# A change to a kernel

A Trainium2 kernel in raw Bass. Each change is traced through the code before it is run; then its result is given, and at the end why.

## The inputs

From the reference program:

~~~python
D_MODEL = 1024
BATCH = 1
SEQ = 1024
DEPTH = 1
N_MIXERS = 2
EPS = 1e-6
ATT_Q_HEADS = 16
ATT_KV_HEADS = 4
ATT_GROUP = ATT_Q_HEADS // ATT_KV_HEADS
ATT_HEAD_DIM = 64
WINDOW = 128
ATT_BLOCK = 128
REL_BUCKETS = 32
REL_MAX_DIST = 128
RET_HEADS = 4
RET_QK_DIM = D_MODEL // RET_HEADS
RET_V_DIM = 2 * RET_QK_DIM
RET_CHUNK = 128
ROPE_BASE = 10000.0
FFN_HIDDEN = -(-8 * D_MODEL // (3 * 256)) * 256
CHUNK = 64
N_MOD = 6
M_HEADS = 4
M_QK_DIM = 128
M_V_DIM = 256
M_QK_WIDTH = M_HEADS * M_QK_DIM
M_V_WIDTH = M_HEADS * M_V_DIM
CONV_WIDTH = 4
A_HEADS = 8
Q_LORA = 384
KV_LORA = 256
QK_NOPE = 128
QK_ROPE = 64
V_HEAD = 128
A_V_WIDTH = A_HEADS * V_HEAD
ROPE_THETA = 10000.0
Q_BLOCK = 128
N_BRANCHES = 2
IN_SIZES = (M_QK_WIDTH, M_QK_WIDTH, M_V_WIDTH, M_V_WIDTH, M_HEADS, M_HEADS,
            Q_LORA, KV_LORA, QK_ROPE, N_BRANCHES * D_MODEL)
D_IN = sum(IN_SIZES)
IN_SPLIT_POINTS = tuple(sum(IN_SIZES[:i + 1]) for i in range(len(IN_SIZES) - 1))
N_GROUPS = 4
def setup_inputs(seed=0):
    out = dict(first_inputs(seed))
    for name, value in second_inputs(seed + 1).items():
        if name != "x":
            out[name + "_2"] = value
    return out
def setup_inputs(seed=0):
    import zlib
    import numpy as np
    out = dict(_drawn_inputs(seed))
    spreads = {}
    factors = {'att_sink': 64.0,
     'mix_norm_pre': 3.931,
     'mix_norm_post': 2.864,
     'ffn_norm_pre': 2.675,
     'ffn_norm_post': 3.423,
     'mod_b_2': 3.458,
     'norm1_g_2': 8.0,
     'conv_b_2': 8.0,
     'igate_b_2': 64.0,
     'fgate_b_2': 7.545,
     'q_norm_g_2': 8.0,
     'kv_norm_g_2': 8.0,
     'w_uq_2': 3.751,
     'norm2_g_2': 5.39,
     'b_group_2': 7.762,
     'b_router_2': 8.0,
     'final_norm_g_2': 7.517}
    for name, (base, spread) in spreads.items():
        noise = np.random.default_rng([zlib.crc32(name.encode()), seed]).standard_normal(out[name].shape)
        drawn = base * np.exp(spread * noise) if base else spread * noise
        out[name] = __import__('jax').numpy.asarray(drawn.astype(out[name].dtype))
    for name, factor in factors.items():
        out[name] = (out[name] * factor).astype(out[name].dtype)
    return out
~~~

## The kernel

This version passes the check below. Parts that the changes do not touch are left out, as marked.

~~~python
from contextlib import ExitStack
import numpy as np
import concourse.bass as bass
from concourse import mybir
F32 = mybir.dt.float32
F32R = mybir.dt.float32r
I32 = mybir.dt.int32
U32 = mybir.dt.uint32
ACT = mybir.ActivationFunctionType
ALU = mybir.AluOpType
AX = mybir.AxisListType
P = 128
D = 1024
KD = D // P
S = 1024
NB = S // P
HALF = 512
EPS = 1e-6
FFN = 2816
KF = FFN // P
KIB = 1024
BASE = 16512
X_AT = BASE
A_AT = X_AT + 32 * KIB
B_AT = A_AT + 64 * KIB
W_AT = B_AT + 64 * KIB
C_AT = W_AT + 24 * KIB
FREE_AT = C_AT + 4 * KIB
# ... lines 29 to 43 left out
    def place(self, name, shape, dt, at):
        return self.nc.alloc_sbuf_tensor_at(name, shape, dt, offset=at)
    def sem(self, name):
        s = self.nc.alloc_semaphore(name=name)
        self.sems.append(s)
        return s
# ... lines 50 to 53 left out
    def weights(self, name, kw, raw_at=None):
        at = W_AT if raw_at else W_AT + 8 * kw
        raw = self.place(name + "_w_raw", [P, 2, kw], F32, raw_at or W_AT)
        hi = self.place(name + "_w_hi", [P, 2, kw], F32R, at)
        lo = self.place(name + "_w_lo", [P, 2, kw], F32R, at + 8 * kw)
# ... lines 59 to 64 left out
    def __init__(self, chip, name, w_dram, kw, hi, lo, raw=None):
        self.chip, self.w_dram, self.hi, self.lo = chip, w_dram, hi, lo
        self.raw = chip.place(name + "_first_raw", [P, kw], F32, FREE_AT + 5 * KIB)[:] if raw is None else raw
        self.arrived, self.hi_made = chip.sem(name + "_arrived"), chip.sem(name + "_first_hi")
# ... lines 69 to 80 left out
    EARLY = 6
    def __init__(self, chip, name, w_dram, w, halves, early=EARLY):
        self.early = early
        self.nc, self.w_dram, self.halves = chip.nc, w_dram, halves
        self.raw, self.hi, self.lo = (t[:, 0, :] for t in w)
        self.arrived, self.hi_made, self.lo_made = (chip.sem(f"{name}_next_{x}") for x in ("arrived", "hi_made", "lo_made"))
    def on_sp(self, sp):
        sp.dma_start(self.raw, self.w_dram[0, :, :]).then_inc(self.arrived, 16)
    def on_act(self, act):
        self.halves.round(range(0, 1))
        act.wait_ge(self.arrived, 16)
        self.nc.scalar.copy(self.hi, self.raw).then_inc(self.hi_made, 1)
        self.halves.round(range(1, self.early))
# ... lines 94 to 100 left out
    def __init__(self, chip, name, w_dram, cond_at, mod_at, places, cols=384, slots=1):
        self.chip, self.w_dram, self.cond_at, self.mod_at, self.COLS, self.slots = chip, w_dram, cond_at, mod_at, cols, slots
# ... lines 103 to 108 left out
        self.w_in = [chip.sem(f"{name}_w_in{u}") for u in range(slots)]
# ... lines 110 to 118 left out
        for w, part in zip(self.w, (slice(0, cut), slice(cut, KD * self.COLS))):
# ... lines 120 to 169 left out
    root, done = (chip.sem(f"{name}_{s}") for s in ("root", "done"))
    sums = chip.psum[:, bank:bank + n // HALF, :].rearrange("p h t -> p (h t)")
# ... lines 172 to 175 left out
    def on_act(act):
        act.wait_ge(summed, 1)
        nc.scalar.activation(out[:], sums, ACT.Sqrt, scale=1.0 / width, bias=chip.eps[:, 0:1]).then_inc(root, 1)
    return on_dve, on_act
def norm_modulate(chip, name, xs, n_k, n, load_x=None, update=None, gain=None, scale_col=None, shift_col=None,
# ... lines 181 to 183 left out
    ring = [chip.place(f"{name}_ring{u}", [P, n], F32, W_AT + 4 * u * KIB) for u in range(4)]
    tt = [chip.place(f"{name}_t{u}", [P, n], F32, at) for u, at in
          enumerate((FREE_AT + 5 * KIB, FREE_AT + 9 * KIB, W_AT + 16 * KIB, W_AT + 20 * KIB))]
    rstd = chip.place(f"{name}_rstd", [P, n], F32, FREE_AT)
    coef = chip.place(name + "_coef", [P, KD], F32, FREE_AT + 13 * KIB + 128)
    q = {s: chip.sem(f"{name}_{s}") for s in ("x_sent", "coef", "square", "paired", "used", "summed", "t", "full_a", "full_d",
                                               "hi", "lo")}
    x_in = [chip.sem(f"{name}_x_in{u}") for u in range(4)]
# ... lines 192 to 194 left out
        y_summed, x_new = chip.sem(name + "_y_summed"), chip.sem(name + "_x_new")
# ... lines 196 to 205 left out
        engine.tensor_tensor(lo[:, k, :], full(k), hi[:, k, :].bitcast(F32), ALU.subtract).then_inc(q["lo"], 1)
# ... lines 207 to 210 left out
    with nc.Block() as block:
# ... lines 212 to 270 left out
        def _(dve):
# ... lines 272 to 305 left out
            for k in range(n_k + 2):
                if k < n_k:
# ... lines 308 to 311 left out
                    if k % 2 == 1:
                        dve.wait_ge(q["t"], n_t)
                        free_ring(dve, k)
                        if scale_col is not None:
# ... lines 316 to 318 left out
                            nc.vector.tensor_scalar(full(k), tt[k % 4][:], coef[:, k:k + 1], None, ALU.mult).then_inc(q["full_d"], 1)
                if whole is None and 2 <= k and k - 2 < n_k:
# ... lines 321 to 334 stand in the diff
    two_early = halves is not None and halves.splits
    own_first = two_early and halves.pair
    second_early = halves is not None and halves.between is not None
    def sums(u):
        return chip.psum[:, 2 * u:2 * u + nh, :].rearrange("p h t -> p (h t)")
    n_pairs = (n_m + 1) // 2
    tail = chunks * (n_m - 2 * (n_pairs - 1))
    def pairs(engine, body, unroll=False):
# ... lines 343 to 352 left out
    with nc.Block() as block:
        @block.sync
        def _(sp):
            if ready:
                sp.sem_inc(w_in[0], 16)
            if "sp" in start:
                start["sp"](sp)
            def load(s, slot):
                sp.wait_ge(hi_made, s + 1)
                sp.wait_ge(lo_made, s + 1)
                sp.dma_start(w_raw[:, slot, :], w_dram[ds(s), :, :].rearrange("m p n -> p (m n)")).then_inc(w_in[slot], 16)
            def body(j, is_last, steps):
                for v in range(steps):
                    load(per * j + v, v % 2)
# ... lines 367 to 385 stand in the diff
                pairs(sp, body)
            if ahead:
                ahead.end_sp(sp)
            if following:
                sp.wait_ge(hi_made, per * (n_pairs - 1) + tail + 1)
                sp.wait_ge(lo_made, per * (n_pairs - 1) + tail + 1)
                following.on_sp(sp)
# ... lines 393 to 395 left out
        def _(act):
# ... lines 397 to 402 stand in the diff
            else:
                if not ready:
                    split(0, 0, 16)
                if halves:
                    halves.on_act(act, (lambda: split(1, 1, 16)) if second_early else None)
# ... lines 408 to 423 left out
            if ahead:
                act.wait_ge(lo_made, per * (n_pairs - 1) + tail + 2)
# ... lines 426 to 429 left out
        def _(pool):
            if "pool" in start:
                start["pool"](pool)
            def body(j, is_last, steps, first=False):
                for v in range(steps):
# ... lines 435 to 442 left out
                    for part in range(parts):
                        cols = slice(part * width, (part + 1) * width)
                        last = nc.gpsimd.tensor_tensor(w_lo[:, v % 2, cols], w_raw[:, v % 2, cols], w_hi[:, v % 2, cols].bitcast(F32),
# ... lines 446 to 480 left out
        def _(pe):
# ... lines 482 to 486 left out
            def body(j, is_last, steps, first=False):
                for v in range(steps):
# ... lines 489 to 501 left out
                    mm.then_inc(used, 1)
# ... lines 503 to 511 left out
            elif halves:
                body(0, False, per, first=True)
                with pe.Fori(1, n_pairs - 1) as j:
                    body(j, False, per)
                body(n_pairs - 1, True, tail)
            else:
                pairs(pe, body, unroll)
            if "pe" in end:
                end["pe"](pe)
# ... lines 521 to 527 stand in the diff
    squared, added, copied, coef_made = (chip.sem(f"{name}_{x}") for x in ("squared", "added", "copied", "coef_made"))
    x_in = chip.sem(name + "_x_in")
# ... lines 530 to 536 left out
    def end_dve(dve):
        dve.wait_ge(squared, KD + 1)
        dve.wait_ge(added, KD + 1)
# ... lines 540 to 551 left out
    def on_pe(pe, j, u):
        if beside:
            beside.on_pe(pe, j, u)
        if other:
            other.on_pe(pe, 2 * j + u)
    def end_sp(sp):
# ... lines 558 to 567 stand in the diff
        act.wait_ge(used, done)
        act.wait_ge(added, 2 * j + u + 1)
        nc.scalar.activation(sq[u][:], sums, ACT.Square).then_inc(squared, 1)
        if gate_col is None:
            nc.scalar.copy(tile_of(y, 2 * j + u), sums).then_inc(copied, 1)
        elif spill is None:
            nc.scalar.activation(tile_of(y, 2 * j + u), sums, ACT.Identity, scale=coef[:, ds(2 * j + u)]).then_inc(copied, 1)
        else:
            if j >= 1:
                act.wait_ge(y_sent[u], 16 * j)
            nc.scalar.activation(y_ring[u][:], sums, ACT.Identity, scale=coef[:, ds(2 * j + u)]).then_inc(copied, 1)
            act.wait_ge(copied, 2 * j + u + 3)
            act.dma_start(spill[2 * j + u, :, :], y_ring[u][:]).then_inc(y_sent[u], 16)
        if other:
            other.on_act(act, 2 * j + u)
    def start_dve(dve):
        if gate_col is not None:
            nc.vector.tensor_tensor(coef[:], chip.mod[:, gate_col:gate_col + KD], post_gain, ALU.mult).then_inc(coef_made, 1)
        nc.vector.memset(acc[:], 0.0).then_inc(added, 1)
        nc.vector.memset(sq[1][:], 0.0).then_inc(squared, 1)
    def on_dve(dve, j, u, sums, used, done):
        if beside:
            beside.on_dve(nc.vector, j, u)
        if following and 2 * j + u == KD - 1:
            following.on_dve(dve)
        dve.wait_ge(squared, 2 * j + u + 1)
        dve.wait_ge(added, 2 * j + u + 1)
        nc.vector.tensor_tensor(acc[:], acc[:], sq[1 - u][:], ALU.add).then_inc(added, 1)
        if other:
# ... lines 597 to 608 stand in the diff
        self.chip, self.nc, self.w_dram, self.y, self.y_acc, self.x_dram = chip, chip.nc, w_dram, y, y_acc, x_dram
        self.g_dram, self.m2_dram, self.s0_dram = g_dram, m2_dram, s0_dram
        place = chip.place
# ... lines 612 to 625 left out
        self.sum = {f"sum{n + 1}": place(f"fi_sum{n + 1}", [P, HALF], F32, A_AT + (48 + 2 * n) * KIB) for n in range(4)}
        def two(name, at, step=2):
            return [place(f"fi_{name}{u}", [P, HALF], F32, at + step * u * KIB) for u in range(2)]
        self.m2_out, self.s0_out = two("m2_out", FREE_AT), two("s0_out", FREE_AT + 14 * KIB)
        self.m2 = two("m2", FREE_AT + 12 * KIB)
# ... lines 631 to 636 stand in the diff
        self.coef = place("fi_coef", [P, 2, KD], F32, FREE_AT + 18 * KIB)
        self.sq = two("sq", B_AT + 60 * KIB)
        self.sq_sum = place("fi_sq_sum", [P, HALF], F32, B_AT + 58 * KIB)
        self.w_out = w_out
        self.out_raw = place("fi_out_raw", [P, KF // 2 * P], F32, A_AT + 56 * KIB)
        self.w_out_dram = w_out_dram
# ... lines 643 to 648 left out
        self.g_sent = [[chip.sem(f"fi_g{h}_sent{u}") for u in range(2)] for h in range(2)]
    def x(self, k, half):
        return self.chip.x[:, k, half * HALF:(half + 1) * HALF]
# ... lines 652 to 671 left out
    def on_sp(self, sp, early):
# ... lines 673 to 675 left out
        def load(j):
            sp.dma_start(self.raw[j % 2][:].rearrange("p m a n -> p m (a n)"),
                         self.w_dram[2 * j:2 * j + 2, :, :].rearrange("m p n -> p m n")).then_inc(self.raw_in[j % 2], 16)
# ... lines 679 to 684 left out
        def store(h, j):
            sp.wait_ge(q[("g0_made", "g1_made")[h]], j + 1)
            sp.dma_start(self.g_dram[h, j, :, :], self.g[h][j % 2][:]).then_inc(self.g_sent[h][j % 2], 16)
# ... lines 688 to 723 left out
        q, chip, mm_ = self.q, self.chip, self.nc.tensor.matmul
        def product(name, j, rows=False):
# ... lines 726 to 783 left out
        q, nc, chip = self.q, self.nc, self.chip
# ... lines 785 to 908 left out
    def on_dve(self, dve, early):
        q, v, chip = self.q, self.nc.vector, self.chip
# ... lines 911 to 931 left out
            v.tensor_tensor(self.x(k, half), self.x(k, half), self.t[k % 2][:], ALU.add).then_inc(q["x_new"], 1)
# ... lines 933 to 935 left out
            v.tensor_tensor(self.t[k % 2][:], self.x(k, half), self.rstd[:], ALU.mult).then_inc(q["t_made"], 1)
# ... lines 937 to 1020 left out
                    v.tensor_tensor(self.sq_sum[:], self.sq_sum[:], self.sq[k % 2][:], ALU.add).then_inc(q["added"], 1)
# ... lines 1022 to 1034 left out
        for j in range(KF):
            u, more = j % 2, j + 1 < KF
# ... lines 1037 to 1073 left out
            if j >= 2:
                dve.wait_ge(self.g_sent[1][u], 16 * (j // 2))
            v.tensor_tensor(self.g[1][u][:], self.w[u][:], self.u[u][:], ALU.mult).then_inc(q["g1_made"], 1)
            self.ended(dve, "up_b", j)
            dve.wait_ge(q["u3"], j + 1)
# ... lines 1079 to 1095 stand in the diff
            def _(sp):
                store = self.on_sp(sp, early)
# ... lines 1098 to 1106 stand in the diff
            @block.scalar
            def _(act):
                self.on_act(act, early)
# ... lines 1110 to 1112 left out
class LoadTiles:
    def __init__(self, tiles, free, until):
        self.tiles, self.free, self.until = tiles, free, until
    def on_act(self, act, m):
        if 1 <= m <= len(self.tiles.tiles):
            self.tiles.load(act, lambda: act.wait_ge(self.free, self.until), (m - 1,))
# ... lines 1119 to 1122 left out
class UpdateAndNorm:
    def __init__(self, chip, acc, y_dram, gain, scale_col, shift_col, x_dram):
        self.chip, self.acc, self.y_dram, self.gain, self.scale_col, self.shift_col, self.x_dram = \
# ... lines 1126 to 1196 stand in the diff
        elif m == 6:
            dve.wait_ge(self.inverted, 1)
# ... lines 1199 to 1205 stand in the diff
                                self.chip.mod[:, self.shift_col + k:self.shift_col + k + 1], ALU.mult, ALU.add)
    def on_pe(self, pe, m):
# ... lines 1208 to 1210 left out
        elif m == 5:
            pe.wait_ge(self.added, 7)
            self.chip.nc.tensor.matmul(self.chip.psum[:, 5, :], self.chip.ones[:], self.sum[:], start=True, stop=True)\
                .then_inc(self.summed, 1)
class LastNorm:
    splits = True
    pair = True
    between = None
    FIRST = (4, 5, 6, 7, 0, 1, 2, 3)
    def __init__(self, chip, y, y_acc, gain, scale_col, shift_col, hi, lo, x_dram):
        self.chip, self.y, self.y_acc, self.gain, self.scale_col, self.shift_col = chip, y, y_acc, gain, scale_col, shift_col
        self.hi, self.lo, self.x_dram = hi, lo, x_dram
        self.rstd_y = chip.place("ln_rstd_y", [P, HALF], F32, FREE_AT)
        self.rstd = chip.place("ln_rstd", [P, HALF], F32, FREE_AT + 2 * KIB)
# ... lines 1225 to 1232 left out
    def x(self, k, half=1):
        return self.chip.x[:, k, half * HALF:(half + 1) * HALF]
    def part(self, t, k, half):
        return t[:, k, half * HALF:(half + 1) * HALF]
    def first_pair(self, pe, w_hi, w_lo, hi, lo, w_lo_made, used):
        chip, mm_ = self.chip, self.chip.nc.tensor.matmul
# ... lines 1239 to 1245 left out
        def early(steps):
# ... lines 1247 to 1262 left out
    def on_act(self, act, split):
        chip = self.chip
        def early(steps):
# ... lines 1266 to 1292 left out
    def on_dve(self, dve, split_first):
        chip, v = self.chip, self.chip.nc.vector
        def early(steps):
# ... lines 1296 to 1315 left out
        v.reciprocal(self.rstd[:], self.rstd[:]).then_inc(self.inverted, 1)
        early(range(6, KD))
        dve.wait_ge(self.inverted, 2)
        dve.wait_ge(self.coef_made, 1)
        dve.wait_ge(self.x_new, KD)
        for k in range(KD + 1):
            if k < KD:
                if k >= 2:
                    dve.wait_ge(self.full_made, k - 1)
                v.tensor_tensor(self.t[k % 2][:], self.x(k), self.rstd[:], ALU.mult).then_inc(self.t_made, 1)
# ... lines 1326 to 1330 left out
def ffn(chip, w_in_dram, w_out_dram, mod_w_dram, att_y, att_acc, y_dram, x_dram, g_dram, m2_dram, s0_dram):
    w_out = chip.weights_in_turns("ffo", KF // 2 * P, A_AT + 16 * KIB)
    g = [chip.place(f"ff{h}_g", [P, KF, 2, HALF], F32R, A_AT + 32 * KIB) for h in range(2)]
    acc = [chip.place(f"ff{h}_yacc", [P, HALF], F32, FREE_AT + (14 + 2 * h) * KIB) for h in range(2)]
    y = chip.place("ff1_y", [P, KD, HALF], F32, A_AT)
# ... lines 1336 to 1344 stand in the diff
    def later(half):
# ... lines 1346 to 1359 stand in the diff
BAND = 3 * P
BIG = -8.0e30
def token_major(chip, pe, a_hi, a_lo, w_hi, w_lo, n_k, width, before, summed, bank=0):
# ... lines 1363 to 1371 left out
class BandWeights:
    KW = KD * P
    TILES = 3 * 4
    def __init__(self, chip, w_dram):
        self.nc, self.w_dram = chip.nc, w_dram
        self.raw = chip.place("ba_raw", [P, 2, self.KW], F32, B_AT + 24 * KIB)
        self.hi = [chip.place(f"ba_w_hi{u}", [P, self.KW], F32R, W_AT + 8 * u * KIB) for u in range(2)]
        self.lo = [chip.place(f"ba_w_lo{u}", [P, self.KW], F32R, W_AT + (16 + 4 * u) * KIB) for u in range(2)]
        self.w_in = [chip.sem(f"ba_w_in{u}") for u in range(2)]
        self.hi_made, self.lo_made = chip.sem("ba_hi_made"), chip.sem("ba_lo_made")
    def load(self, sp, s):
        if s >= 2:
            sp.wait_ge(self.lo_made, s - 1)
        sp.dma_start(self.raw[:, s % 2, :], self.w_dram[s, :, :]).then_inc(self.w_in[s % 2], 16)
# ... lines 1386 to 1392 left out
def opening(chip, A, h_hi, h_lo, v, bias, bias_table_dram, weights):
# ... lines 1394 to 1399 left out
    ring = [chip.place(f"op_sq{u}", [P, S], F32, B_AT + (32 + 4 * u) * KIB) for u in range(4)]
    full = [chip.place(f"op_full{u}", [P, S], F32, FREE_AT + 4 * u * KIB) for u in range(2)]
    rstd = chip.place("op_rstd", [P, S], F32, FREE_AT + 8 * KIB)
# ... lines 1403 to 1420 left out
    x_in, sc_in, sh_in = ([chip.sem(f"op_{n}_in{u}") for u in range(4)] for n in ("x", "sc", "sh"))
# ... lines 1422 to 1611 left out
def band_attention(chip, weights, sink_dram, h_hi, h_lo, bias, v, y, ahead):
# ... lines 1613 to 1637 left out
        lo, hi = max(0, n - 1), min(NB, n + 2)
# ... lines 1639 to 1650 left out
    with nc.Block() as block:
# ... lines 1652 to 1751 left out
        def _(pe):
# ... lines 1753 to 1765 left out
            def scores(j):
# ... lines 1767 to 1771 left out
                for i in range(2):
                    rows = slice(i * DH, (i + 1) * DH)
# ... lines 1774 to 1809 left out
class Halves:
    splits = False
    def __init__(self, chip, name, y, hi, lo, n_k, slot=0, first=0, between=None):
        self.between = between
        self.nc, self.y, self.hi, self.lo, self.n_k, self.slot, self.first = chip.nc, y, hi, lo, n_k, slot, first
        self.hi_made, self.lo_made = chip.sem(name + "_hi_made"), chip.sem(name + "_lo_made")
# ... lines 1816 to 1823 left out
    def on_act(self, act, second=None):
        if second:
            self.round(range(self.first, self.between))
            second()
            self.round(range(self.between, self.n_k))
        else:
            self.round(range(self.first, self.n_k))
# ... lines 1831 to 1835 left out
class LateHalves(Halves):
    def __init__(self, chip, name, y, hi, lo, n_k, steps, y_made, slot):
        super().__init__(chip, name, y, hi, lo, n_k, slot, between=5)
        self.steps, self.y_made = steps, y_made
    def on_act(self, act, second=None):
        for k in range(self.n_k):
            if k == self.between:
                second()
                act.wait_ge(self.y_made, 4 * XH + 1)
            self.nc.scalar.copy(self.hi[:, k, :], self.y[:, k, :]).then_inc(self.hi_made, 1)
    def on_dve(self, dve):
        for step in self.steps:
# ... lines 1848 to 1854 stand in the diff
        self.whole = [chip.place(f"{name}_raw{n}", [P, len(tiles), HALF], F32, at) for n, (tiles, at) in enumerate(groups)]
# ... lines 1856 to 1861 stand in the diff
        wait()
        for n in groups:
            tiles = self.tiles[n]
            for k in tiles[-2:]:
                engine.wait_ge(self.sent[k % 2], 16 * (k // 2) + 16)
# ... lines 1867 to 1873 stand in the diff
            dve.wait_ge(self.hi_made, k + 1)
            self.nc.vector.tensor_tensor(self.lo[:, k, :], self.raw(k), self.hi[:, k, :].bitcast(F32),
# ... lines 1876 to 1879 left out
def latents(chip, A, h_hi, h_lo, lat, ckv_hi, ckv_lo, key_hi, key_lo, table, sums, weights, halves, kept):
    nc = chip.nc
    KEY, GATES, CQ = KV_K, KV_K + 1, KV_K + 2
    raw_at = B_AT + 40 * KIB
    sq = {0: chip.place("lat_sq0", [P, S], F32, B_AT + 8 * KIB), 1: chip.place("lat_sq1", [P, S], F32, B_AT + 12 * KIB),
          CQ: sums[0], CQ + 1: chip.place("lat_sq3", [P, S], F32, B_AT + 20 * KIB), CQ + 2: sums[1]}
    rstd = chip.place("ckv_rstd", [P, S], F32, B_AT + 48 * KIB)
# ... lines 1887 to 1891 left out
    def start_act(act):
        act.sem_inc(q["copied"], 2)
        act.dma_start(table[:], A["rope"]).then_inc(q["loaded"], 16)
        act.dma_start(fold[:], A["fold"]).then_inc(q["loaded"], 16)
        weights.load_v(act)
        act.wait_ge(halves.early_lo, KD)
        act.wait_ge(halves.lo_made, KD)
        act.dma_start(kept.dram, h_lo[:].bitcast(F32)).then_inc(kept.sent, 16)
    def on_act(act, j, u, sums, used, done):
# ... lines 1901 to 1964 left out
    def __init__(self, chip, tile):
        self.tile = tile
        self.dram = chip.nc.dram_tensor("h2_lo_kept", [P, KD, S], F32).ap()
        self.sent, self.back = chip.sem("kept_sent"), chip.sem("kept_back")
    def load(self, sp, first, end):
        sp.dma_start(self.tile[:, first:end, :].bitcast(F32), self.dram[:, first:end, :]).then_inc(self.back, 16)
# ... lines 1971 to 1975 left out
        self.hi = chip.place("la_w_hi", [P, self.WN], F32R, W_AT + 4 * KIB)
        self.lo = chip.place("la_w_lo", [P, self.WN], F32R, W_AT + 8 * KIB)
# ... lines 1978 to 1980 left out
        self.w_in, self.hi_made, self.lo_made, self.vw_in, self.vw_hi = \
# ... lines 1982 to 1994 left out
    def load(self, sp, h):
        sp.dma_start(self.raw[:], self.w_dram[ds(h), :, :].rearrange("h p n -> p (h n)")).then_inc(self.w_in, 16)
# ... lines 1997 to 2000 left out
        self.chip, self.w_dram, self.table_dram, self.kept = chip, w_dram, table_dram, kept
        width = 4 * Q_K * P
        self.raw = chip.place("tq_raw", [P, width], F32, A_AT + 14 * KIB)
        self.hi = chip.place("tq_w_hi", [P, width], F32R, A_AT + 20 * KIB)
        self.lo = chip.place("tq_w_lo", [P, width], F32R, A_AT + 26 * KIB)
# ... lines 2006 to 2012 left out
        self.w_in, self.w_hi, self.w_lo, self.table_in, self.projected, self.made, self.hi_made, self.lo_made = \
# ... lines 2014 to 2023 left out
    def store(self, sp, g):
        for r in range(2):
            sp.wait_ge(self.hi_made, 2 * g + r + 1)
            sp.dma_start(self.dram[2 + r, g * P:(g + 1) * P, :], self.part_hi[g][r][:].bitcast(F32)).then_inc(self.stored[g], 16)
        for r in range(2):
            sp.wait_ge(self.lo_made, 2 * g + r + 1)
            sp.dma_start(self.dram[r, g * P:(g + 1) * P, :], self.part_lo[g][r][:].bitcast(F32)).then_inc(self.stored[g], 16)
    def load(self, sp, h, out, arrived):
        for part in range(self.PARTS):
            sp.dma_start(out[part * 32:(part + 1) * 32, :].bitcast(F32), self.dram[part, ds(32 * h, 32), :]).then_inc(arrived, 16)
# ... lines 2034 to 2092 left out
    rstd = chip.place("cq_rstd", [P, S], F32, X_AT + 12 * KIB)
# ... lines 2094 to 2377 left out
    def __init__(self, chip, gates, bias_dram, rows_dram, g_cols, first):
        self.chip, self.gates, self.bias_dram, self.rows_dram, self.g_cols = chip, gates, bias_dram, rows_dram, g_cols
        self.first = first
        self.r = chip.place("gr_rows", [XH, 7, S], F32, X_AT + 4 * KIB)
        self.bias = chip.place("gr_bias", [XH, 2], F32, FREE_AT + 16 * KIB)
        self.g_blocks = chip.place("gr_blocks", [XH * NB, P], F32, FREE_AT + 17 * KIB)
        self.loaded, self.step, self.stored, self.g_in, self.g_turned = \
            (chip.sem("gr_" + s) for s in ("loaded", "step", "stored", "g_in", "g_turned"))
# ... lines 2386 to 2446 left out
    def __init__(self, chip, w_dram):
        self.nc, self.w_dram = chip.nc, w_dram
        self.raw = chip.place("ml_raw", [P, 2, KD * P], F32, X_AT + 4 * KIB)
        self.hi = chip.place("ml_hi", [P, 2, KD * P], F32R, X_AT + 12 * KIB)
        self.lo = chip.place("ml_lo", [P, 2, KD * P], F32R, X_AT + 20 * KIB)
        self.arrived = [chip.sem(f"ml_first_in{m}") for m in range(2)]
        self.hi_made = chip.sem("ml_first_hi")
    def on_sp(self, sp):
        for m in range(2):
            sp.dma_start(self.raw[:, m, :], self.w_dram[m, :, :]).then_inc(self.arrived[m], 16)
    def on_act(self, act):
        for m in range(2):
            act.wait_ge(self.arrived[m], 16)
            self.nc.scalar.copy(self.hi[:, m, :], self.raw[:, m, :]).then_inc(self.hi_made, 1)
# ... lines 2461 to 2484 left out
    later = chip.place("ml_later", [P, P], F32, FREE_AT + 17 * KIB)
# ... lines 2486 to 2494 left out
    w_in = [chip.sem(f"ml_w_in{u}") for u in range(2)]
# ... lines 2496 to 2499 left out
        first = max(c * HALF, j * P)
# ... lines 2501 to 2525 left out
            nc.vector.tensor_tensor(t1[:, i, :], sums_of(i, c), rc[:, 1, :], ALU.mult).then_inc(s_["t_made"], 1)
# ... lines 2527 to 2681 left out
                        nc.vector.tensor_copy(wsum[:, c, :], wt[:, u % 2, :]).then_inc(s_["added"], 1)
# ... lines 2683 to 2818 left out
    def on_sp(sp, j, u):
        m = 2 * j + u
        sp.wait_ge(halves.lo_made, m + 1)
        sp.wait_ge(x_in[u], 16 * j + 16)
        sp.dma_start(tile_of(chip.x, m), load_x[:, ds(m), :].rearrange("p m t -> p (m t)")).then_inc(x_in[u], 16)
    def start_act(act):
        act.sem_inc(summed, 1)
    def on_act(act, j, u, sums, used, done):
        act.wait_ge(added, 2 * j + u + 3)
        act.wait_ge(summed, 2 * j + u + 1)
        nc.scalar.activation(sq[u][:], tile_of(chip.x, 2 * j + u), ACT.Square).then_inc(squared, 1)
# ... lines 2830 to 2846 left out
NE = G * EPG
N_MORE = (TOPK * S - NE) // P
N_BLK = NE + N_MORE
# ... lines 2850 to 3186 left out
def experts_programs(chip, raw, xg, h_tm_dram, sums_dram, more_rows, token_ids, slot_w, weights, in_blk, of_blk, combine):
# ... lines 3188 to 3190 left out
    LAST = N_BLK - 1
# ... lines 3192 to 3530 left out
    def start_act(self, act):
        self.chip.nc.scalar.activation(self.warm[:], self.chip.ones[:, 0:1], ACT.Sqrt)
# ... lines 3533 to 3583 left out
def two_blocks(nc, A):
    with ExitStack() as ctx:
# ... lines 3586 to 3588 left out
        x_mid = nc.dram_tensor("x_mid", [P, KD, S], F32).ap()
# ... lines 3590 to 3759 left out
~~~

## The check

Each version is built for the chip and then run in the instruction-level simulator with its race detector on. The run must end, and the outputs must be finite and agree with the reference within bounds. A version can fail by a data race, a semaphore race, a deadlock, NaN or inf, wrong values, a read of memory that it has not written, or a refusal by the build. The simulator fills memory that was never written with NaN and refuses most reads of bytes that still belong to an earlier tile. The race detector takes semaphore waits and drains, with what follows from them, as order. Queue order serves between TensorE's matmuls and transposes, except in the row-tile case below; on another engine it does not order a compute instruction's write after an earlier compute instruction's read, whatever the distance. It also counts as data races, when nothing orders them, two engines on one PSUM bank and 32-partition quadrant, reads included; two matmuls from different row tiles of one tiling mode into one bank and quadrant; and two Pool instructions in which different Q7 cores both read or both write the same 16 partitions, the cores being counted from each operand's start partition. A wait on an engine's compute instruction covers its earlier compute instructions. Most reads of SBUF or PSUM bytes last written under another tensor's name are refused, padding included.

## Change 1, to the kernel above

~~~diff
--- before.py
+++ after.py
@@ -321,14 +321,14 @@
                     make_lo(nc.vector, k - 2)
 def gemm(chip, name, w_dram, n_m, n_k, hi, lo, n, banks_read, on_act=None, on_dve=None, on_pool=None,
          on_sp=None, on_pe=None, start=None, end=None, chunks=1, raw_at=None, halves=None, unroll=False, w=None, ahead=None,
-         following=None, first_sp=None, second_sp=None):
+         following=None, second_sp=None, second_in=None, second_free=None):
     nc = chip.nc
     start, end = start or {}, end or {}
     nh = n // HALF
     n_kc = n_k // chunks
     w_raw, w_hi, w_lo = w or chip.weights(name, n_kc * P, raw_at)
     ready = 1 if w else 0
-    w_in = [chip.sem(f"{name}_w_in{u}") for u in range(2)]
+    w_in = [chip.sem(f"{name}_w_in0"), second_in or chip.sem(f"{name}_w_in1")]
     hi_made, lo_made, used = chip.sem(name + "_w_hi_made"), chip.sem(name + "_w_lo_made"), chip.sem(name + "_used")
     first_lo = chip.sem(name + "_first_lo")
     per = 2 * chunks
@@ -367,19 +367,23 @@
                     if on_sp and v % chunks == chunks - 1:
                         on_sp(sp, j, v // chunks)
             def loaded_body():
-                for v in range(1, per):
+                for v in range(2 if second_in else 1, per):
                     load(v, v % 2)
-                    if first_sp and v == 1:
-                        first_sp(sp)
                     if on_sp and v // chunks == 1 and v % chunks == 0:
                         on_sp(sp, 0, 0)
-                if on_sp:
-                    on_sp(sp, 0, 1)
-                if second_sp:
-                    second_sp(sp)
+            def body_behind_loaded():
+                for v in range(per):
+                    load(per + v, v % 2)
+                    if on_sp and v == 0:
+                        on_sp(sp, 0, 1)
+                    if second_sp and v % chunks == chunks - 1:
+                        second_sp(sp, v // chunks)
+                    if on_sp and v % chunks == chunks - 1:
+                        on_sp(sp, 1, v // chunks)
             if ready:
                 loaded_body()
-                with sp.Fori(1, n_pairs - 1) as j:
+                body_behind_loaded()
+                with sp.Fori(2, n_pairs - 1) as j:
                     body(j, False, per)
                 body(n_pairs - 1, True, tail)
             else:
@@ -397,6 +401,8 @@
             def split(slot, s, arrived):
                 act.wait_ge(w_in[slot], arrived)
                 act.wait_ge(used, s + 1)
+                if second_free and isinstance(s, int) and s == 1:
+                    second_free(act)
                 nc.scalar.copy(w_hi[:, slot, :], w_raw[:, slot, :]).then_inc(hi_made, 1)
             if halves and halves.splits:
                 halves.on_act(act, lambda slot=0: split(slot, slot, 16))
@@ -521,7 +527,7 @@
 def tile_of(t, i):
     return t[:, ds(i), :].rearrange("p m t -> p (m t)")
 def project(chip, name, w_dram, n_k, hi, lo, n, y, acc, post_gain, gate_col, chunks=1, raw_at=None, load_x=None, beside=None, halves=None,
-            spill=None, other=None, w=None, unroll=False, first_sp=None, second_sp=None, following=None):
+            spill=None, other=None, w=None, unroll=False, second_sp=None, second_in=None, second_free=None, following=None):
     nc = chip.nc
     sq = [chip.place(f"{name}_sq{u}", [P, n], F32, FREE_AT + (5 + 4 * u) * KIB) for u in range(2)]
     coef = chip.place(name + "_coef", [P, KD], F32, FREE_AT + 13 * KIB + 256)
@@ -558,10 +564,9 @@
         if load_x is not None:
             sp.dma_start(chip.x[:], load_x).then_inc(x_in, 16)
             sp.wait_ge(x_in, 16)
-    def start_act(act):
-        if gate_col is not None:
+    def on_act(act, j, u, sums, used, done):
+        if gate_col is not None and u == 0 and not (isinstance(j, int) and j > 0):
             act.wait_ge(coef_made, 1)
-    def on_act(act, j, u, sums, used, done):
         if following and 2 * j + u == KD - 1:
             act.wait_ge(used, done - 1)
             following.on_act(act)
@@ -597,12 +602,13 @@
             other.on_dve(dve, 2 * j + u)
     gemm(chip, name, w_dram, KD, n_k, hi, lo, n, lambda pe, j, u: pe.wait_ge(copied, 2 * j + u + 1),
          on_act=on_act, on_dve=on_dve, on_sp=beside and beside.on_sp, on_pe=on_pe,
-         start={"act": start_act, "dve": start_dve, "sp": start_sp, "pe": start_pe},
+         start={"dve": start_dve, "sp": start_sp, "pe": start_pe},
          end={"sp": end_sp, "dve": end_dve, "pe": end_pe, "act": end_act},
-         chunks=chunks, raw_at=raw_at, halves=halves, unroll=unroll or other is not None, w=w, following=following, second_sp=second_sp, first_sp=first_sp)
+         second_in=second_in, chunks=chunks, raw_at=raw_at, halves=halves, unroll=unroll or other is not None, w=w, following=following, second_sp=second_sp, second_free=second_free)
 class Sevenths:
     EARLY = 7
     G_AT = A_AT + 32 * KIB
+    G_LAST_AT = X_AT + 28 * KIB
     FIRST_ORDER = ("gate_a", "gate_b")
     ORDER = ("sum2", "sum1", "sum3", "sum4", "up_b")
     def __init__(self, chip, w_dram, w_out_dram, w_out, y, y_acc, x_dram, g_dram, m2_dram, s0_dram):
@@ -631,6 +637,7 @@
         self.s0 = [place("fi_s0_0", [P, HALF], F32, A_AT + 62 * KIB), place("fi_s0_1", [P, HALF], F32, FREE_AT + 16 * KIB)]
         self.v, self.w, self.u = two("v", FREE_AT, 6), two("w", FREE_AT + 2 * KIB, 6), two("u", FREE_AT + 4 * KIB, 6)
         self.g = [two("g0_", W_AT + 16 * KIB), two("g1_", W_AT + 20 * KIB)]
+        self.g_last = place("fi_g_last", [P, HALF], F32, self.G_LAST_AT)
         self.rstd_y = place("fi_rstd_y", [P, 2, HALF], F32, FREE_AT + 4 * KIB)
         self.rstd = place("fi_rstd", [P, HALF], F32, FREE_AT + 8 * KIB)
         self.t = two("t", FREE_AT + 10 * KIB)
@@ -1079,17 +1086,21 @@
             v.tensor_tensor(self.v[u][:], self.result("up_b", j), self.v[u][:], ALU.add).then_inc(q["c21"], 1)
             dve.wait_ge(q["c21"], j + 1)
             dve.wait_ge(self.s0_in[u], 16 * (j // 2) + 16)
-            if j >= 2:
+            if j >= 2 and more:
                 dve.wait_ge(self.g_sent[0][u], 16 * (j // 2))
-            v.tensor_tensor(self.g[0][u][:], self.s0[u][:], self.v[u][:], ALU.mult).then_inc(q["g0_made"], 1)
+            v.tensor_tensor(self.g[0][u][:] if more else self.g_last[:], self.s0[u][:], self.v[u][:], ALU.mult).then_inc(q["g0_made"], 1)
             if more:
                 lo("up_b", j + 1)
             if j == 2:
                 dve.wait_ge(q["out_hi"], 1)
                 v.tensor_tensor(self.w_out[2][:, 0, :], self.out_raw[:], self.w_out[1][:, 0, :].bitcast(F32), ALU.subtract)\
                     .then_inc(q["out_lo"], 1)
+    def g_left(self, engine):
+        for h in range(2):
+            engine.wait_ge(self.g_sent[h][0], 16 * (KF // 2))
+        engine.wait_ge(self.g_sent[0][1], 16 * (KF // 2 - 1))
     GATE, SCALE, SHIFT = 2 * KD, 32, 24
-    def run(self, early):
+    def run(self, early, second_in):
         q = self.q
         with self.nc.Block() as block:
             @block.sync
@@ -1098,9 +1109,9 @@
                 early.load(sp, lambda: self.ended(sp, "sum2", KF - 1), (1, 2))
                 early.load(sp, lambda: self.ended(sp, "sum1", KF - 1), (3,))
                 early.load(sp, lambda: self.ended(sp, "sum3", KF - 1), (5,))
+                sp.dma_start(self.w_out[0][:, 1, :], self.w_out_dram[1, :, :]).then_inc(second_in, 16)
                 store(1, KF - 1)
                 early.load(sp, lambda: sp.wait_ge(early.lo_made, self.EARLY), (4,))
-                store(0, KF - 1)
             @block.tensor
             def _(pe):
                 self.on_pe(pe)
@@ -1126,71 +1137,62 @@
             chip, acc, y_dram, gain, scale_col, shift_col, x_dram
         self.rstd = chip.place("un_rstd", [P, HALF], F32, FREE_AT + 2 * KIB)
         self.coef = chip.place("un_coef", [P, KD], F32, FREE_AT + 4 * KIB)
-        self.ring = [chip.place(f"un_ring{u}", [P, HALF], F32, FREE_AT + (7 + 4 * u) * KIB) for u in range(2)]
         self.t = chip.place("un_t", [P, HALF], F32, W_AT + 22 * KIB)
         self.sum = chip.place("un_sum", [P, HALF], F32, FREE_AT + 14 * KIB)
         self.y_summed, self.y_root, self.y_inverted, self.y_scaled, self.x_new, self.squared, self.added, self.summed, self.root, \
-            self.inverted, self.t_made, self.x_sent, self.x_in = \
+            self.inverted, self.t_made, self.x_sent, self.x_in, self.y_in, self.rest_in = \
             (chip.sem("un_" + s) for s in ("y_summed", "y_root", "y_inverted", "y_scaled", "x_new", "squared", "added", "summed", "root",
-                                           "inverted", "t_made", "x_sent", "x_in"))
-        self.y_in = [chip.sem(f"un_y_in{u}") for u in range(2)]
+                                           "inverted", "t_made", "x_sent", "x_in", "y_in", "rest_in"))
     def x(self, k):
         return self.chip.x[:, k, 0:HALF]
-    def load_x(self, sp):
-        sp.dma_start(self.chip.x[:], self.x_dram).then_inc(self.x_in, 16)
-    def load_y(self, act, k):
-        if k >= 2:
-            act.wait_ge(self.y_scaled, k - 1)
-        act.dma_start(self.ring[k % 2][:], self.y_dram[k, :, :]).then_inc(self.y_in[k % 2], 16)
+    def beside(self, k):
+        return self.chip.x[:, k, HALF:S]
+    def load_rows(self, sp, part):
+        rows = slice(4 * part, 4 * part + 4)
+        sp.dma_start(self.chip.x[:, rows, 0:HALF], self.x_dram[:, rows, 0:HALF]).then_inc(self.x_in, 16)
+        sp.dma_start(self.chip.x[:, rows, HALF:S], self.y_dram[rows, :, :].rearrange("k p t -> p k t")).then_inc(self.y_in, 16)
     def on_act(self, act, m):
         if m == 0:
             act.wait_ge(self.y_summed, 1)
             act.activation(self.rstd[:], self.chip.psum[:, 5, :], ACT.Sqrt, scale=1.0 / D, bias=self.chip.eps[:, 0:1]).then_inc(self.y_root, 1)
-            for k in range(2):
-                self.load_y(act, k)
-        elif m == 1:
-            for k in range(2, 6):
-                self.load_y(act, k)
-        elif m == 2:
-            for k in range(6, KD):
-                self.load_y(act, k)
-        elif m <= 4:
-            act.wait_ge(self.x_new, KD)
-            if m == 3:
+        elif m in (3, 4):
+            act.wait_ge(self.x_new, 4 * m - 8)
+            if m == 4:
                 act.dma_start(self.x_dram[:, :, 0:HALF], self.chip.x[:, :, 0:HALF]).then_inc(self.x_sent, 16)
-            for n in (2 * m - 6, 2 * m - 5):
-                if n >= 1:
-                    act.wait_ge(self.added, 2 * n - 1)
-                for u in range(2):
-                    act.activation(self.ring[u][:], self.x(2 * n + u), ACT.Square).then_inc(self.squared, 1)
+            for k in range(4 * m - 12, 4 * m - 8):
+                act.activation(self.beside(k), self.x(k), ACT.Square).then_inc(self.squared, 1)
         elif m == 5:
             act.wait_ge(self.summed, 1)
             act.activation(self.rstd[:], self.chip.psum[:, 5, :], ACT.Sqrt, scale=1.0 / D, bias=self.chip.eps[:, 0:1]).then_inc(self.root, 1)
+        elif m == 6:
+            act.wait_ge(self.added, KD - 1)
+            act.dma_start(self.chip.x[:, :, HALF:S], self.x_dram[:, :, HALF:S]).then_inc(self.rest_in, 16)
+        elif m == 7:
+            act.wait_ge(self.rest_in, 16)
     def on_dve(self, dve, m):
         v = self.chip.nc.vector
         if m == 0:
             v.scalar_tensor_tensor(self.coef[:], self.chip.mod[:, self.scale_col:self.scale_col + KD], 1.0, self.gain, ALU.add, ALU.mult)
             dve.wait_ge(self.y_root, 1)
             v.reciprocal(self.rstd[:], self.rstd[:]).then_inc(self.y_inverted, 1)
-        elif m <= 2:
+        elif m in (2, 3):
             dve.wait_ge(self.y_inverted, 1)
-            dve.wait_ge(self.x_in, 16)
-            for k in range(4 * m - 4, 4 * m):
-                dve.wait_ge(self.y_in[k % 2], 16 * (k // 2 + 1))
+            dve.wait_ge(self.x_in, 16 * (m - 1))
+            dve.wait_ge(self.y_in, 16 * (m - 1))
+            for k in range(4 * m - 8, 4 * m - 4):
                 if k >= 1:
                     dve.wait_ge(self.x_new, k)
-                v.tensor_tensor(self.t[:], self.ring[k % 2][:], self.rstd[:], ALU.mult).then_inc(self.y_scaled, 1)
+                v.tensor_tensor(self.t[:], self.beside(k), self.rstd[:], ALU.mult).then_inc(self.y_scaled, 1)
                 dve.wait_ge(self.y_scaled, k + 1)
                 v.tensor_tensor(self.x(k), self.x(k), self.t[:], ALU.add).then_inc(self.x_new, 1)
-        elif m <= 4:
-            for n in (2 * m - 6, 2 * m - 5):
-                dve.wait_ge(self.squared, 2 * n + 2)
-                if n == 0:
-                    v.tensor_tensor(self.sum[:], self.ring[0][:], self.ring[1][:], ALU.add).then_inc(self.added, 1)
+        elif m == 4:
+            for k in range(1, KD):
+                dve.wait_ge(self.squared, k + 1)
+                if k == 1:
+                    v.tensor_tensor(self.sum[:], self.beside(0), self.beside(1), ALU.add).then_inc(self.added, 1)
                 else:
-                    for u in range(2):
-                        dve.wait_ge(self.added, 2 * n - 1 + u)
-                        v.tensor_tensor(self.sum[:], self.sum[:], self.ring[u][:], ALU.add).then_inc(self.added, 1)
+                    dve.wait_ge(self.added, k - 1)
+                    v.tensor_tensor(self.sum[:], self.sum[:], self.beside(k), ALU.add).then_inc(self.added, 1)
         elif m == 5:
             dve.wait_ge(self.root, 1)
             v.reciprocal(self.rstd[:], self.rstd[:]).then_inc(self.inverted, 1)
@@ -1199,7 +1201,7 @@
             dve.wait_ge(self.x_sent, 16)
             for k in range(KD):
                 v.tensor_tensor(self.x(k), self.x(k), self.rstd[:], ALU.mult).then_inc(self.t_made, 1)
-        else:
+        elif m == 7:
             for k in range(KD):
                 dve.wait_ge(self.t_made, k + 1)
                 v.tensor_scalar(self.x(k), self.x(k), self.coef[:, k:k + 1],
@@ -1336,9 +1338,11 @@
     gate_up = Sevenths(chip, w_in_dram, w_out_dram, w_out, att_y, att_acc, x_dram, g_dram, m2_dram, s0_dram)
     first = TileHalves(chip, "ff0g", g_dram[0], gate_up.g_sent[0],
                        ((range(0, 3), A_AT + 56 * KIB), (range(3, 7), A_AT), (range(7, 11), A_AT + 8 * KIB), (range(11, 15), X_AT + 16 * KIB),
-                        (range(15, 19), A_AT), (range(19, 21), X_AT + 24 * KIB), (range(21, 22), X_AT + 28 * KIB)),
-                       g[0][:, :, 0, :], g[0][:, :, 1, :], first=Sevenths.EARLY, between=11)
-    gate_up.run(first)
+                        (range(15, 19), A_AT), (range(19, 21), X_AT + 24 * KIB)),
+                       g[0][:, :, 0, :], g[0][:, :, 1, :], first=Sevenths.EARLY, between=11,
+                       last=(gate_up.g_last, gate_up.q["g0_made"], KF))
+    second_in = chip.sem("ff0o_second_in")
+    gate_up.run(first, second_in)
     second = TileHalves(chip, "ff1g", g_dram[1], gate_up.g_sent[1],
                         ((range(0, 6), X_AT), (range(6, 11), X_AT + 12 * KIB), (range(11, 16), X_AT + 22 * KIB), (range(16, 22), A_AT)),
                         g[1][:, :, 0, :], g[1][:, :, 1, :], first=SECOND_EARLY, between=SECOND_EARLY + 3)
@@ -1346,14 +1350,14 @@
         return LaterModulation(chip, f"ff{half}m", mod_w_dram[8 * half:8 * half + 8, :, :], KD, (6 + 3 * half) * KD,
                                (B_AT + 56 * KIB, A_AT + 27 * KIB))
     project(chip, "ff0o", w_out_dram, KF, g[0][:, :, 0, :], g[0][:, :, 1, :], HALF, None, acc[0], chip.gains[:, 3, :], 40, chunks=2,
-            beside=later(0), spill=y_dram, halves=first, w=w_out, unroll=True, first_sp=lambda sp: first.load(sp, lambda: None, (6,)),
+            beside=later(0), spill=y_dram, halves=first, w=w_out, second_in=second_in, unroll=True, second_free=gate_up.g_left,
             other=LoadTiles(second, first.lo_made, KF), following=NextProduct(chip, "ff1o", w_out_dram, w_out, second, SECOND_EARLY))
     update = UpdateAndNorm(chip, acc[0], y_dram, chip.gains[:, 4, :], 56, 48, x_dram)
-    def load_x(sp):
+    def load_rows(sp, part):
         sp.wait_ge(second.lo_made, KF)
-        update.load_x(sp)
+        update.load_rows(sp, part)
     project(chip, "ff1o", w_out_dram, KF, g[1][:, :, 0, :], g[1][:, :, 1, :], HALF, y, acc[1], chip.gains[:, 3, :], 40, chunks=2,
-            beside=later(1), other=update, halves=second, w=w_out, unroll=True, second_sp=load_x)
+            beside=later(1), other=update, halves=second, w=w_out, unroll=True, second_sp=load_rows)
     return y, acc[1]
 AH, AG, DH = 16, 4, 64
 HPG = AH // AG
@@ -1848,7 +1852,8 @@
             step(dve, XH - 1, 1)
         super().on_dve(dve)
 class TileHalves(Halves):
-    def __init__(self, chip, name, g_dram, sent, groups, hi, lo, first, between):
+    def __init__(self, chip, name, g_dram, sent, groups, hi, lo, first, between, last=None):
+        self.last = last
         super().__init__(chip, name, None, hi, lo, KF, first=first, between=between)
         self.g_dram, self.sent = g_dram, sent
         self.tiles = [tiles for tiles, _ in groups]
@@ -1856,6 +1861,8 @@
         self.arrived = [chip.sem(f"{name}_in{n}") for n in range(len(groups))]
         self.place_of = {k: (n, i) for n, tiles in enumerate(self.tiles) for i, k in enumerate(tiles)}
     def raw(self, k):
+        if self.last and k == KF - 1:
+            return self.last[0][:]
         n, i = self.place_of[k]
         return self.whole[n][:, i, :]
     def load(self, engine, wait, groups):
@@ -1867,7 +1874,10 @@
             engine.dma_start(self.whole[n][:], self.g_dram[tiles[0]:tiles[-1] + 1, :, :].rearrange("k p t -> p k t")).then_inc(self.arrived[n], 16)
     def round(self, ks):
         for k in ks:
-            self.nc.scalar.wait_ge(self.arrived[self.place_of[k][0]], 16)
+            if self.last and k == KF - 1:
+                self.nc.scalar.wait_ge(self.last[1], self.last[2])
+            else:
+                self.nc.scalar.wait_ge(self.arrived[self.place_of[k][0]], 16)
             self.nc.scalar.copy(self.hi[:, k, :], self.raw(k)).then_inc(self.hi_made, 1)
     def subtract(self, dve, ks):
         for k in ks:
~~~

### Trace

1. Hunks in order.
 - `gemm`: `first_sp` goes; `second_in` may serve as `w_in[1]`; `second_free` is called in `split`.
 - SP schedule: `loaded_body` skips load 1 with `second_in`; new `body_behind_loaded` covers j=1; `Fori` starts at 2.
 - `project`: the `coef_made` wait moves from `start_act` to `on_act`.
 - `Sevenths`: `g_last` at X_AT+28K receives g0 of j=21; `g_left`; raw slot 1 of `w_out` is loaded on SP; `store(0, KF - 1)` goes.
 - `UpdateAndNorm`: the y ring goes; y rows land in `x[:, k, HALF:S]`; `load_rows` sends two parts on `x_in` and `y_in`; hooks move; `rest_in` is new.
 - `ffn`, `TileHalves`: group 6 goes, `last` comes.

2. SP schedule, chunks=2, n_m=8: per=4, n_pairs=4, tail=4. ff0o: loads 2,3, then 4..7, `Fori(2,3)` gives 8..11, the tail 12..15. ff1o starts at load 1. `on_sp` order is (0,0) after load 2, (0,1) after load 4, (1,0) after load 5, (1,1) after load 7. Does load 4 need `on_sp(0,1)`? It waits `hi_made`, `lo_made` >= 5. Split s waits `used >= s + 1`. The slot reuse makes the offset 2, so these waits need split 2, hence PE step 0 only. That precedes the m=1 hooks, so no cycle appears.

3. `second_in`: the DMA gives 16 in the gate/up block; split 1 waits `w_in[1]` >= 16; load 3 brings 32 after its `hi_made` >= 4, `lo_made` >= 4 waits. The counts agree. Raw slot 1 lies at A_AT+21.5K to 27K. The SP wait before it is sum3's end at j=21; which operands use those bytes is in left-out lines, so nothing rests on it.

4. `g_left`: g0_0, g0_1 and g1_0 occupy W_AT+16K..22K. Even j has 11 stores, so 16*11=176. Odd j of g0, without 21, has 10, so 160. The waits 176, 176, 160 match. `split(1, 1, 16)` passes s=1, and the pool's low half follows `hi_made`. g1_1 starts at W_AT+22K, past two 11 KiB halves (2*1408*4 bytes each). This closes.

5. `g_last`: 2 KiB at X_AT+28K. Group 5 ends there (24K + 4K). DVE writes it after `result("up_b", 21)`, the last product in `ORDER`. The ACT copy waits `g0_made` >= 22; the DVE subtract waits `hi_made` >= 22. Does the second half's group at X_AT+22K..32K overwrite it early? `LoadTiles` waits `first.lo_made` >= 22, which closes that. Groups 0 to 5 do not include tile 21, and `raw` and `round` bypass `place_of` for it. Tiles 19, 20 need `sent` 160 and 176, both reached without the dropped store.

6. `coef_made`: at j=0, u=0 the wait is kept before the first use of `coef`; DVE makes it in `start_dve`. No cycle.

7. `load_rows` memory. SP waits `second.lo_made` >= 22, so the raw tiles in X are consumed. Part 0 writes rows 0..3, x in the low columns and y in the high ones. The y_dram writes come from ff0o; `end_act` is left out, and the old ACT loads needed the same completion. The second-half high copies of ff1o on ACT follow `end_act` in its queue and feed `lo_made`, so SP inherits whatever ACT waited for.

8. Hook data. m=2 on DVE: k=0..3, `y_scaled` then `x_new` 1..4. m=3: k=4..7, to 8. ACT m=3 waits `x_new` >= 4 and squares rows 0..3 into `beside(k)`, whose y was read before `x_new` k+1. ACT m=4 waits 8 and squares the rest, `squared` = 8. DVE m=4: k=1..7 wait `squared` 2..8 and give `added` 7. PE m=5 waits `added` >= 7. ACT m=6 waits the same before the DMA over `beside`. DVE m=6 waits `x_sent` 16. ACT m=7 waits `rest_in` 16. The x_dram store touches columns 0..511 and the reload 512..1023. All consistent.

9. Semaphores of `load_rows`. Each part does `.then_inc(self.x_in, 16)` and `.then_inc(self.y_in, 16)`. DVE m=2 waits `x_in` >= 16 and `y_in` >= 16; m=3 waits 32. Can part 1's increments arrive while the wait for 16 is open?
 - SP order in ff1o: load 4, `on_sp(0,1)`, load 5, part 0, `on_sp(1,0)`, load 6, load 7, part 1.
 - No SP wait on `x_in` or `y_in` stands between the parts.
 - Load 7 waits `hi_made`, `lo_made` >= 8, which is split 5. Split 5 waits `w_in[1]` for load 5, sent before part 0, and `used` >= 6, which is PE step 3. Neither shows that part 0 landed.

10. Does anything order part 1 after DVE's m=2 wait? That hook comes after DVE waits `squared` >= 3, and of its increments `y_scaled`, `x_new`, ACT waits for `x_new` only, at m=3 and m=4. PE step 3 belongs to m=1. Load 7 therefore does not depend on DVE having passed m=2. `on_sp(1,0)` of the modulation is left out, but it stands for m=2 with one slot; nothing printed ties it to the x update's m=2 wait.

11. Does queue order rescue it? The Trainium skill's DMA page says a DMA's 16 increments come from engines finishing independently, that completion is not FIFO per issuing engine, and that two DMAs in flight on one semaphore can fill each other's count. So `x_in` >= 16 can be met by a mix of part 0 and part 1 increments, and likewise `y_in`. The old code had one `x_in` DMA, and its two y semaphores were guarded by `act.wait_ge(self.y_scaled, k - 1)` before reuse. That guard went with `load_y`. `g_sent` and `w_in[slot]` also keep one DMA per semaphore until its wait has passed.

12. The consequence is in ff1o at m=2: a threshold wait two unordered increments can meet, and with it a possible read of rows 0..3 before they land. The wait itself is the first object. Steps 2 to 6 and 8 gave no earlier fault; the raw slot 1 region stays unseen. The forecast is a semaphore race on `un_x_in` or `un_y_in`; the residual doubt is whether the detector accepts increments of one issuing queue as ordered.

Verdict before the run: it fails with a semaphore race (chance of passing: 24 in 100).

### Result

The version passed the check. It also gave the right result on a Trainium2 chip.

## Why change 1 passed

A near version failed with a data race:

~~~text
RaceCondition: Single-core race (core 0)
WRITE(ffo_w_split_5205) without proper synchronization with prior op READ(fi_g0_1_5257) that updates fi_g0_sent1 to 176, but this WRITE only waited on fi_g0_sent1 >= 160 since its last clear or decrement (16 increments before that are not counted). The prior op is SDMA packets on HWDGE queue of SP (qSPDynamicHW) engines 0,1,2,3,4,5,6,7,8,9,10,11,12,13,14,15 (#192 on engine 0).
[cut]
~~~

From that version to this one (the hunks that bear on the fault; 9 others are left out):

~~~diff
--- before.py
+++ after.py
@@ -404,4 +402,6 @@
                 act.wait_ge(w_in[slot], arrived)
                 act.wait_ge(used, s + 1)
+                if second_free and isinstance(s, int) and s == 1:
+                    second_free(act)
                 nc.scalar.copy(w_hi[:, slot, :], w_raw[:, slot, :]).then_inc(hi_made, 1)
             if halves and halves.splits:
@@ -1085,7 +1087,7 @@
             dve.wait_ge(q["c21"], j + 1)
             dve.wait_ge(self.s0_in[u], 16 * (j // 2) + 16)
-            if j >= 2:
+            if j >= 2 and more:
                 dve.wait_ge(self.g_sent[0][u], 16 * (j // 2))
-            v.tensor_tensor(self.g[0][u][:], self.s0[u][:], self.v[u][:], ALU.mult).then_inc(q["g0_made"], 1)
+            v.tensor_tensor(self.g[0][u][:] if more else self.g_last[:], self.s0[u][:], self.v[u][:], ALU.mult).then_inc(q["g0_made"], 1)
             if more:
                 lo("up_b", j + 1)
@@ -1094,4 +1096,8 @@
                 v.tensor_tensor(self.w_out[2][:, 0, :], self.out_raw[:], self.w_out[1][:, 0, :].bitcast(F32), ALU.subtract)\
                     .then_inc(q["out_lo"], 1)
+    def g_left(self, engine):
+        for h in range(2):
+            engine.wait_ge(self.g_sent[h][0], 16 * (KF // 2))
+        engine.wait_ge(self.g_sent[0][1], 16 * (KF // 2 - 1))
     GATE, SCALE, SHIFT = 2 * KD, 32, 24
     def run(self, early, second_in):
@@ -1107,5 +1113,4 @@
                 store(1, KF - 1)
                 early.load(sp, lambda: sp.wait_ge(early.lo_made, self.EARLY), (4,))
-                store(0, KF - 1)
             @block.tensor
             def _(pe):
@@ -1345,5 +1351,5 @@
                                (B_AT + 56 * KIB, A_AT + 27 * KIB))
     project(chip, "ff0o", w_out_dram, KF, g[0][:, :, 0, :], g[0][:, :, 1, :], HALF, None, acc[0], chip.gains[:, 3, :], 40, chunks=2,
-            beside=later(0), spill=y_dram, halves=first, w=w_out, second_in=second_in, unroll=True, first_sp=lambda sp: first.load(sp, lambda: None, (6,)),
+            beside=later(0), spill=y_dram, halves=first, w=w_out, second_in=second_in, unroll=True, second_free=gate_up.g_left,
             other=LoadTiles(second, first.lo_made, KF), following=NextProduct(chip, "ff1o", w_out_dram, w_out, second, SECOND_EARLY))
     update = UpdateAndNorm(chip, acc[0], y_dram, chip.gains[:, 4, :], 56, 48, x_dram)
~~~

The easiest place to break is the reuse of the `fi_g0`/`fi_g1` slots in W as `ffo` weight space, once raw slot 1 arrives early. `fi_g0_1` lies at W_AT+18K to 20K, inside the 22 KiB of split weights. The near version issued the `second_in` load before `store(0, KF - 1)`, so `split(1, 1, 16)` no longer waited for anything behind that store. Its message fits that: the WRITE to `ffo_w_split` knew only `fi_g0_sent1 >= 160`, while the store's READ of `fi_g0_1` brings 176. The 160 fits two printed waits: the DVE wait before tile 21, and the SP wait for tile 19 in the load of group 5, which stands before the `second_in` load. The message does not say which one it counts. The message does not name the writing engine.

This version removes that read: tile 21 goes to `self.g_last[:]`, is copied from SBUF after `g0_made` reaches 22, and is never stored. `second_free(act)` then runs `g_left` before the slot 1 copy: 176 for both even slots, 160 for `g_sent[0][1]`. The Pool low half follows `hi_made`, so it is covered too. `fi_g1_1` starts at W_AT+22K, outside.

Before the change, load 1 was issued behind the stores on the SP queue, and split 1 waited for it; that was likely the protection. The rule, from the message, is that before a compute instruction overwrites what an SP DMA reads, a wait must reach the value the reading DMA brings, unless another wait already implies that the read is over.

The trace in hindsight. Steps 9 to 12 went wrong. They took two `.then_inc(self.x_in, 16)` without a printed wait on `x_in` or `y_in` between the parts as enough for a semaphore race. Steps 10 and 11 showed only that no order was found in the printed lines, and step 12 turned that into the likeliest result. The run shows the checker accepted it; whether a left-out wait or its treatment of one queue's increments is the reason, the printed code does not settle. The skill page's warning about two DMAs in flight on one semaphore still stands, and one right chip run does not refute it.

Step 3 named the end of sum3 as the SP wait before the `second_in` load. The load of group 5 stands between them and also waits for `g_sent[0][1]` at 160 and `g_sent[0][0]` at 176; neither covers the near version's store of tile 21 from `fi_g0_1`. Step 4 counted `g_left` rightly, but never asked which reader had raced in the near version. Step 5 checked what overwrites `g_last` later, but did not name what held X_AT+28K before: the `sum4` weight slot did, inside the bytes that `chip.x` covers, and the old code loaded group 6 there only in the next block. Step 11's claim that `w_in[slot]` keeps one DMA until its wait has passed holds, since load 3 waits for split 1.

To carry over. When a load is moved ahead of stores whose reads it used to follow, list every buffer its consumer overwrites and check that a wait reaches the last store's value on each semaphore, or that another wait implies that the store's read is over. Two DMAs sharing a semaphore are a risk to weigh, not by themselves a certain refusal.
